# A change to a kernel

A Trainium2 kernel in raw Bass. Each change is traced through the code before it is run; then its result is given, and at the end why.

## The inputs

From the reference program:

~~~python
D_MODEL = 1024
BATCH = 1
SEQ = 1024
DEPTH = 1
DEC_BATCH = 8
DEC_SEQ = 1
PAST_LEN = 8192
PAGE_SIZE = 128
N_META = 16
RET_HEADS = 4
RET_HEAD_DIM = 128
RET_W = RET_HEADS * RET_HEAD_DIM
CONV_CH = D_MODEL - RET_W
CONV_WIDTH = 31
CHUNK = 128
ROPE_BASE = 10000.0
D_FF = ((8 * D_MODEL // 3 + 255) // 256) * 256
IN_COLS = 4 * RET_W + 2 * CONV_CH
EPS = 1e-6
kernel_name = "hymba_retnet_conformer_decode_step"
_drawn_inputs = setup_inputs
def setup_inputs(seed: int = 0) -> dict:
    key = jax.random.key(seed)
    ks = jax.random.split(key, 20)
    f32 = jnp.float32
    nrm = lambda k, shape, s: jax.random.normal(k, shape, f32) * s
    gain = lambda k: 1.0 + nrm(k, (DEPTH, D_MODEL), 0.05)
    return {
        "x_prompt": nrm(ks[0], (BATCH, SEQ, D_MODEL), 1.0),
        "x_sample": nrm(ks[1], (DEC_BATCH, DEC_SEQ, D_MODEL), 1.0),
        "state_ret": nrm(ks[2], (DEPTH, DEC_BATCH, RET_HEADS, RET_HEAD_DIM, RET_HEAD_DIM), 0.1),
        "state_conv": nrm(ks[3], (DEPTH, DEC_BATCH, CONV_WIDTH - 1, CONV_CH), 0.5),
        "meta_tokens": nrm(ks[4], (N_META, D_MODEL), 1.0),
        "norm_mix_pre": gain(ks[5]),
        "norm_mix_post": gain(ks[6]),
        "norm_ffn_pre": gain(ks[7]),
        "norm_ffn_post": gain(ks[8]),
        "w_in": nrm(ks[9], (DEPTH, D_MODEL, IN_COLS), D_MODEL ** -0.5),
        "conv_w": nrm(ks[10], (DEPTH, CONV_WIDTH, CONV_CH), CONV_WIDTH ** -0.5),
        "conv_b": nrm(ks[11], (DEPTH, CONV_CH), 0.02),
        "conv_ln_g": 1.0 + nrm(ks[12], (DEPTH, CONV_CH), 0.05),
        "conv_ln_b": nrm(ks[13], (DEPTH, CONV_CH), 0.02),
        "w_out": nrm(ks[14], (DEPTH, RET_W + CONV_CH, D_MODEL), (RET_W + CONV_CH) ** -0.5),
        "w_ffn_in": nrm(ks[15], (DEPTH, D_MODEL, 2 * D_FF), D_MODEL ** -0.5),
        "w_ffn_out": nrm(ks[16], (DEPTH, D_FF, D_MODEL), D_FF ** -0.5),
    }
def setup_inputs(seed=0):
    import zlib
    import numpy as np
    out = dict(_drawn_inputs(seed))
    spreads = {}
    factors = {'conv_ln_b': 4.899}
    for name, (base, spread) in spreads.items():
        noise = np.random.default_rng([zlib.crc32(name.encode()), seed]).standard_normal(out[name].shape)
        drawn = base * np.exp(spread * noise) if base else spread * noise
        out[name] = __import__('jax').numpy.asarray(drawn.astype(out[name].dtype))
    for name, factor in factors.items():
        out[name] = (out[name] * factor).astype(out[name].dtype)
    return out
~~~

## The kernel

This version passes the check below. Parts that the changes do not touch are left out, as marked.

~~~python
from contextlib import ExitStack
import concourse.bass as bass
from concourse import mybir
ALU = mybir.AluOpType
ACT = mybir.ActivationFunctionType
AX_X = mybir.AxisListType.X
F32 = mybir.dt.float32
F32R = mybir.dt.float32r
P = 128
D = 1024
SEQ = 1024
META = 16
NS = 8
H = 4
DH = 128
RW = H * DH
CC = D - RW
CT = CC // P
CW = 31
DFF = 2816
KT = D // P
# ... lines 22 to 26 left out
TILES = SEQ // P
IN_CHUNKS = [(0, 350), (350, 350), (700, T_IN - 700)]
OC = T_OUT // 3
OUT_CHUNKS = [(i * OC, OC) for i in range(3)]
UPAD = CW - 1
UCOLS = UPAD + T_IN
NG = DFF // (2 * P)
SLOTS = 4
FRAW = 3
FSLOTS = 6
N_IN = 24
# ... lines 38 to 44 stand in the diff
PAIRS = [(0, 2), (2, 4), (4, 6), (6, TILES)]
LEADS = 2
C_DECEND, C_DECMETA, C_EPS = 128, 132, 136
N_TAB = 140
def gammas():
    return [1.0 - 2.0 ** (-5.0 - h) for h in range(H)]
def build(nc, x_prompt, x_sample, state_ret, state_conv, meta, n_mix_pre, n_mix_post, n_ffn_pre,
          n_ffn_post, w_in, conv_w, conv_b, ln_g, ln_b, w_out, w_ffn_in, w_ffn_out,
          tab, tab_mask, tab_rope,
          y_prompt, y_sample, ret_prompt, conv_prompt, ret_sample, conv_sample):
    ctx = ExitStack()
    with ctx:
# ... lines 57 to 65 left out
        DD = C + SLOTS * 4096 + FSLOTS * 8192
# ... lines 67 to 106 left out
        sprod = at("sprod", [P, CT, NS, CW - 1], CTAIL + 10240)
# ... lines 108 to 114 left out
        u = at("u", [P, CT, UCOLS], DD)
        cacc = at("cacc", [P, 2, SEQ], DD + CT * UCOLS * 4)
        yn = at("yn", [P, 2, CC], DD + CT * UCOLS * 4)
        sg = at("sg", [P, 2, OC], DD + 5 * 4096)
        small = DD + CT * UCOLS * 4 + 2 * SEQ * 4
        t_sm = at("t_sm", [P, N_TAB], small)
        cw = at("cw", [P, CT, CW + 3], small + 608)
        ys = at("ys", [P, CT, NS], small + 1152)
        ysc = at("ysc", [P, CT, NS], small + 1280)
        st = at("st", [P, 160], small + 1408)
# ... lines 125 to 128 left out
        ident = t_sm[:, 0:P]
        last_u = R[0:CW - 1, 1].rearrange("p a n -> p (a n)")
        new_u = sqj[0:NS, :, :].rearrange("p a n -> p (a n)")
        ps = ctx.enter_context(nc.psum_tensor("ps", [P, 8, 512], F32))
# ... lines 133 to 142 left out
        s_ab, s_t1, s_vg = sem("ab_evacuated"), sem("qk_times_cos"), sem("vg_evacuated")
# ... lines 144 to 149 left out
        s_vTt, s_S, s_vtok, s_ktok, s_st, s_O, s_kv, s_R, s_sq, s_red, s_ovar, s_orstd, s_on, s_oT, s_ret, s_rhi, s_rlo = (
            sem(n) for n in ("v_transposed", "scores_done", "v_tok_done", "k_tok_done", "scores_masked", "o_done",
                             "kv_done", "R_done", "o_squared", "o_sumsq", "o_var", "o_rstd", "o_normed",
                             "oT_done", "ret_out", "ret_hi", "ret_lo"))
# ... lines 154 to 156 left out
        s_yT, s_bn, s_bna, s_lvar, s_lrstd, s_nm, s_yn, s_ynT, s_cs, s_chi, s_clo = (sem(n) for n in (
            "y_transposed", "bn_stats_done", "bn_aggr_done", "ln_var", "ln_rstd", "ln_shift", "y_normed",
            "yn_transposed", "conv_out", "conv_hi", "conv_lo"))
# ... lines 160 to 165 left out
        s_wojob, s_wo = sem("out_job_done"), sem("out_evacuated")
# ... lines 167 to 179 left out
        block = ctx.enter_context(nc.Block())
        def ffn_part(j, first):
            return (j % 2, j // 2) if first else divmod(j, 3)
        CREDIT_AB = 6
        def in_bank(r, c):
            return (r % 2) * 3 + c
        def three_pass(out, hi, lo, mhi, mlo, first, last):
            nc.tensor.matmul(out, hi, mhi, start=first, stop=False)
            nc.tensor.matmul(out, lo, mhi, start=False, stop=False)
            return nc.tensor.matmul(out, hi, mlo, start=False, stop=last)
# ... lines 190 to 198 stand in the diff
        def _(sp):
            sp.dma_start(t_sm[:, :], tab[:, :]).then_inc(s_tab, 16)
            sp.dma_start(gain_pre[:, :], n_mix_pre[0:1, :].to_broadcast([P, D])).then_inc(s_gpre, 16)
            w_in_v = w_in[0].rearrange("(k p) n -> p k n", p=P)
            w_out_v = w_out[0].rearrange("(k p) n -> p k n", p=P)
            w_gu_v = w_ffn_in[0].rearrange("(k p) n -> p k n", p=P)
            def load_unit(r, cols, done):
                sp.wait_ge(s_wlo, done)
                sp.dma_start(raw[:, r, :].rearrange("p (k n) -> p k n", k=KT), cols).then_inc(raw_in[r], 16)
            def load_ab(un):
# ... lines 209 to 227 left out
            sp.wait_ge(s_wlo, SLOTS + N_IN)
# ... lines 229 to 236 left out
            for r in range(SLOTS):
                sp.wait_ge(s_rsout[r], 16)
                sp.wait_ge(s_os, r + 1)
                load_unit(r, w_out_v[:, :, r * P:(r + 1) * P], N_IN + r + 1)
            sp.wait_ge(s_R, TILES + 1)
            sp.dma_start(ret_prompt[0, 0].rearrange("h d e -> d h e"), R[:, TILES % 2]).then_inc(s_rp, 16)
            for r in range(SLOTS):
                load_unit(r, w_out_v[:, :, (SLOTS + r) * P:(SLOTS + r + 1) * P], N_IN + SLOTS + r + 1)
# ... lines 245 to 252 left out
            sp.wait_ge(s_wlo, SLOTS + N_IN + N_OUT)
            with sp.Fori(0, NG) as g:
                for r in range(FSLOTS):
                    sp.wait_ge(f_wlo, FSLOTS * g + r + 1)
                    if r < 4:
                        src = w_gu_v[:, :, bass.ds(g * (2 * P) + (r // 2) * P + (r % 2) * DFF, P)]
                        dst = f_raw[:, r % FRAW, :].rearrange("p (k n) -> p k n", k=KT)
                    else:
                        src = w_ffn_out[0, bass.ds(g * (2 * P) + (r - 4) * P, P), :]
                        dst = f_raw[:, r % FRAW, :]
                    sp.dma_start(dst, src).then_inc(fraw_in[r % FRAW], 16)
            sp.wait_ge(s_up, 6 * NG)
            sp.dma_start(g_last[:, :], n_ffn_post[0:1, :].to_broadcast([P, D])).then_inc(s_glast, 16)
            for t in range(9):
# ... lines 267 to 271 left out
                dst = y_prompt[0, c0:c0 + n, :] if t < TILES else y_sample[:, 0, :]
# ... lines 273 to 279 left out
        def _(pool):
            g = nc.gpsimd
            def power(dst, src, wait, count, done):
                pool.wait_ge(wait, count)
                g.tensor_tensor(dst, src, nhalf[0:src.shape[0], 0:src.shape[1]], ALU.pow).then_inc(done, 1)
# ... lines 285 to 288 left out
            for t in range(9):
                n = rows_of(t)
                power(st[0:n, 20 + t:21 + t], st[0:n, 10 + t:11 + t], s_var, t + 1, s_rstd)
# ... lines 292 to 300 left out
            for j in range(24):
# ... lines 302 to 308 left out
                pool.wait_ge(s_t1, CREDIT_AB + j + 1)
# ... lines 310 to 313 left out
            def ln_power(n):
                m = P if n < TILES else NS
                q = 80 + 3 * (n % 2)
                power(st[0:m, q + 1:q + 2], st[0:m, q:q + 1], s_lvar, n + 1, s_lrstd)
            def conv_lo(i):
                pool.wait_ge(s_chi, i + 1)
                c = slice(PAIRS[i][0] * P, PAIRS[i][1] * P) if i < len(PAIRS) else slice(SEQ, T_OUT)
                src = u[:, :, META + c.start:META + c.stop] if i < len(PAIRS) else ys[:, :, :]
                g.tensor_tensor(mix_lo[:, H:KT, c], src, mix_hi[:, H:KT, c].bitcast(F32),
                                ALU.subtract).then_inc(s_clo, 1)
            gam = gammas()
            for hh in range(H):
                pool.wait_ge(s_state[hh], 16)
# ... lines 327 to 336 stand in the diff
            def mix_power(t):
                n = OUT_TILES[t][1]
                power(st[0:n, 114 + t:115 + t], st[0:n, 105 + t:106 + t], s_mvar, t + 1, s_mr)
            def h_power(t):
                n = OUT_TILES[t][1]
                power(st[0:n, 141 + t:142 + t], st[0:n, 132 + t:133 + t], s_hvar, t + 1, s_hr)
            def act_lo_part(i, j, first):
                f, c = ffn_part(j, first)
                c0, n = OUT_CHUNKS[c]
# ... lines 346 to 364 left out
            def out_power(t):
                n, q = OUT_TILES[t][1], 86 + 3 * (t % 2)
                power(st[0:n, q + 2:q + 3], st[0:n, q + 1:q + 2], s_fvar, t + 1, s_fr)
# ... lines 368 to 376 left out
        def _(act):
# ... lines 378 to 383 left out
            act.sem_inc(s_ab, CREDIT_AB)
            act.sem_inc(s_vg, CREDIT_AB)
            act.sem_inc(s_wo, CREDIT_AB)
            def x_square(t):
# ... lines 388 to 391 left out
                s.activation(junk0[0:n, :], x_st[0:n, t, :], ACT.Square,
                             accum_out=st[0:n, t:t + 1]).then_inc(s_ss, 1)
            def x_hi(t):
                act.wait_ge(s_xT, t + 1)
                src = ps2[:, 2 + t % 2, :].rearrange("p (k n) -> p k n", k=KT)
                if t == 0:
                    s.copy(xn_hi[:, :, 0:META], src[:, :, 0:META])
                    s.copy(xn_hi[:, :, META + SEQ:T_IN], src[:, :, META:META + NS]).then_inc(s_xhi, 1)
                else:
                    c0 = META + (t - 1) * P
                    s.copy(xn_hi[:, :, c0:c0 + P], src).then_inc(s_xhi, 1)
            def w_split_hi(n):
                act.wait_ge(raw_in[n % SLOTS], 16 * (n // SLOTS + 1))
                m = n - SLOTS
                if 0 <= m < N_IN - SLOTS:
                    act.wait_ge(s_job, 3 * (m + 1))
                if N_IN - SLOTS <= m < N_IN:
                    act.wait_ge(s_job, 3 * N_IN - SLOTS + m - (N_IN - SLOTS) + 1)
                elif m >= N_IN:
                    act.wait_ge(s_wojob, 2 * SLOTS + m - N_IN + 1)
                s.copy(w_hi[:, n % SLOTS, :], raw[:, n % SLOTS, :]).then_inc(s_whi, 1)
            x_square(0)
            x_square(1)
            for t in range(9):
# ... lines 416 to 418 left out
                if t in (2, 5):
                    w_split_hi(t // 3)
            act.wait_ge(s_cwT, 1)
            s.copy(cw[:, :, :], ps[:, 6, 0:CT * (CW + 3)].rearrange("p (a n) -> p a n", a=CT)).then_inc(s_cw, 1)
            def tap_product(k):
                w = CW - 1 - k
                win = u[:, 0, META + w:META + w + SEQ]
                if k == 0:
                    act.wait_ge(s_glu, 3)
                    s.activation(cacc[:, 1, :], win, ACT.Identity, bias=cw[:, 0, CW:CW + 1],
# ... lines 429 to 435 left out
            for un in range(N_IN - SLOTS):
                w_split_hi(un + LEADS)
# ... lines 438 to 440 left out
                for c, (c0, n) in enumerate(IN_CHUNKS):
# ... lines 442 to 444 left out
                    src = ps[:, in_bank(un, c), 0:n]
                    if kind == 0:
                        s.copy(u[:, r, UPAD + c0:UPAD + c0 + n], src).then_inc(s_ab, 1)
                    elif kind == 1:
                        if jg >= 2:
                            act.wait_ge(s_glu, jg - 1)
                        s.activation(swp[:, jg % 2, 0:n], src, ACT.Sigmoid).then_inc(s_ab, 1)
                    elif kind <= 3:
# ... lines 453 to 456 left out
                        s.copy(swp[0:64, j % 2, 0:n], src[64:128]).then_inc(s_sw, 1)
                        s.copy(swp[64:128, j % 2, 0:n], src[0:64]).then_inc(s_sw, 1)
                    else:
                        s.copy(vT[:, r, c0:c0 + n], src).then_inc(s_vg, 1)
                    if 2 <= un < 8:
                        tap_product(3 * (un - 2) + c)
                    elif 24 <= j < 48 and j % 2:
                        tap_product(18 + (j - 24) // 2)
                    elif j == 48:
                        tap_product(CW - 1)
            w_split_hi(N_IN - 2)
            w_split_hi(N_IN - 1)
            def g_silu(j):
                c0, n = IN_CHUNKS[j // H]
                act.wait_ge(s_job, 3 * (N_IN - SLOTS) + j + 1)
                act.wait_ge(s_rot, 24)
                s.activation(gT[:, j % H, c0:c0 + n], ps[:, 6, 0:n], ACT.Silu).then_inc(s_vg, 1)
# ... lines 474 to 484 left out
            def ret_hi(i):
                a, b = PAIRS[i]
                act.wait_ge(s_ret, b)
                s.copy(mix_hi[:, 0:H, a * P:b * P], gT[:, :, META + a * P:META + b * P]).then_inc(s_rhi, 1)
            def conv_hi(i):
                c = slice(PAIRS[i][0] * P, PAIRS[i][1] * P) if i < len(PAIRS) else slice(SEQ, T_OUT)
                if i == 0:
                    act.wait_ge(s_job, 3 * N_IN)
                act.wait_ge(s_cs, CT * (PAIRS[i][1] if i < len(PAIRS) else TILES + 1))
                src = u[:, :, META + c.start:META + c.stop] if i < len(PAIRS) else ys[:, :, :]
# ... lines 495 to 502 stand in the diff
                m = P if n < TILES else NS
                q = 80 + 3 * (n % 2)
                act.wait_ge(s_nm, n + 1)
                if n >= 2:
                    act.wait_ge(s_ynT, n - 1)
# ... lines 508 to 514 stand in the diff
                c0 = META + n * P
                act.wait_ge(s_ynT, n + 1)
                for ct in range(CT):
                    dst = u[:, ct, c0:c0 + P] if n < TILES else ys[:, ct, :]
                    s.activation(dst, ps[:, 7, ct * P:ct * P + m], ACT.Silu,
                                 bias=cw[:, ct, CW + 2:CW + 3], scale=cw[:, ct, CW + 1:CW + 2]).then_inc(s_cs, 1)
            g_silu(1)
            v_tok(0)
# ... lines 523 to 530 stand in the diff
                if n == 0:
                    act.wait_ge(s_csout, 32)
                if n >= 1:
# ... lines 534 to 581 stand in the diff
            def mix_sum(t):
                n = OUT_TILES[t][1]
                act.wait_ge(s_mT, t + 1)
                if t == 1:
                    act.wait_ge(s_mss, 1)
                elif t >= 2:
                    act.wait_ge(s_hss, t - 1)
                s.activation(sq3[0:n, :], ps2[0:n, 2, :], ACT.Square,
                             accum_out=st[0:n, 96 + t:97 + t]).then_inc(s_mss, 1)
            def h_sum(t):
# ... lines 592 to 596 left out
                s.activation(sq3[0:n, :], h[t][0:n, :], ACT.Square,
                             accum_out=st[0:n, 123 + t:124 + t]).then_inc(s_hss, 1)
            def xf_split_hi(t):
                c0, n = OUT_TILES[t]
                act.wait_ge(s_hT, t + 1)
                src = ps2[:, 3, :].rearrange("p (k n) -> p k n", k=KT)
                for i in range(2):
                    s.copy(xf_his[i][:, :, c0:c0 + n], src[:, 4 * i:4 * i + 4, 0:n]).then_inc(s_fhi, 1)
# ... lines 605 to 613 left out
            act.wait_ge(s_wlo, SLOTS + N_IN + N_OUT)
            for t in range(11):
                for i in MIX_STEPS[t][0]:
                    wo_evac(i)
# ... lines 618 to 621 left out
                if t == 5:
                    for l in range(5, 9):
                        c0, n = OUT_TILES[l]
                        src = x_prompt[0, c0:c0 + n, :] if l < TILES else x_sample[:, 0, :]
                        act.dma_start(h[l][0:n, :], src).then_inc(s_h_in[l], 16)
# ... lines 627 to 632 left out
                for i in {3: (0,), 4: (1, 2), 5: (3,)}.get(t, ()):
# ... lines 634 to 658 left out
            for t in range(9):
# ... lines 660 to 663 left out
                s.activation(sq_last[0:n, :], ps2[0:n, t % 2, :], ACT.Square,
                             accum_out=st[0:n, 86 + 3 * (t % 2):87 + 3 * (t % 2)]).then_inc(s_fss, 1)
        @block.vector
        def _(dve):
            v = nc.vector
            dve.sem_inc(s_wlo, SLOTS)
            dve.sem_inc(s_t1, CREDIT_AB)
# ... lines 671 to 673 left out
            def x_var(t):
                n = rows_of(t)
                dve.wait_ge(s_ss, t + 1)
                v.tensor_scalar(st[0:n, 10 + t:11 + t], st[0:n, t:t + 1], 1.0 / D, EPS,
                                ALU.mult, ALU.add).then_inc(s_var, 1)
            def x_scale(t):
# ... lines 680 to 683 left out
                v.scalar_tensor_tensor(out=xs_st[0:n, t % 3, :], in0=x_st[0:n, t, :],
                                       scalar=st[0:n, 20 + t:21 + t], in1=gain_pre[0:n, :],
                                       op0=ALU.mult, op1=ALU.mult).then_inc(s_xs, 1)
            def x_lo(t):
                dve.wait_ge(s_xhi, t + 1)
                src = ps2[:, 2 + t % 2, :].rearrange("p (k n) -> p k n", k=KT)
                if t == 0:
                    v.tensor_tensor(xn_lo[:, :, 0:META], src[:, :, 0:META],
                                    xn_hi[:, :, 0:META].bitcast(F32), ALU.subtract)
                    v.tensor_tensor(xn_lo[:, :, META + SEQ:T_IN], src[:, :, META:META + NS],
                                    xn_hi[:, :, META + SEQ:T_IN].bitcast(F32), ALU.subtract).then_inc(s_xlo, 1)
                else:
                    c0 = META + (t - 1) * P
                    v.tensor_tensor(xn_lo[:, :, c0:c0 + P], src, xn_hi[:, :, c0:c0 + P].bitcast(F32),
                                    ALU.subtract).then_inc(s_xlo, 1)
            def w_split_lo(n):
                dve.wait_ge(s_whi, n + 1)
                v.tensor_tensor(w_lo[:, n % SLOTS, :], raw[:, n % SLOTS, :],
                                w_hi[:, n % SLOTS, :].bitcast(F32), ALU.subtract).then_inc(s_wlo, 1)
            def conv_tap(k):
                ct, w = 1 + k // CW, CW - 1 - k % CW
                win = u[:, ct, META + w:META + w + SEQ]
                if k >= 1:
                    dve.wait_ge(s_tap, k)
                if w == CW - 1:
                    dve.wait_ge(s_glu, 3 * (ct + 1))
                    v.tensor_scalar(cacc[:, 0, :], win, cw[:, ct, w:w + 1], cw[:, ct, CW:CW + 1],
                                    ALU.mult, ALU.add).then_inc(s_tap, 1)
                else:
                    v.scalar_tensor_tensor(out=win if w == 0 else cacc[:, 0, :], in0=win,
                                           scalar=cw[:, ct, w:w + 1], in1=cacc[:, 0, :],
# ... lines 715 to 717 left out
            for t in range(9):
# ... lines 719 to 723 left out
                if t in (3, 6):
                    w_split_lo(t // 3 - 1)
            x_lo(8)
            def sample_taps():
                dve.wait_ge(s_cw, 1)
                dve.wait_ge(s_scT, 1)
                for ct in range(CT):
                    for j in range(2):
                        src = ps[:, 6 + ct // 2, (ct % 2) * 240 + j * 120:(ct % 2) * 240 + (j + 1) * 120]
                        v.tensor_tensor(sprod[:, ct, 4 * j:4 * j + 4, :], src.rearrange("p (b w) -> p b w", b=4),
                                        cw[:, ct, 0:CW - 1].unsqueeze(1).to_broadcast([P, 4, CW - 1]),
# ... lines 735 to 738 left out
                v.tensor_tensor(ysc[:, :, :], ysc[:, :, :],
                                cw[:, :, CW:CW + 1].to_broadcast([P, CT, NS]), ALU.add).then_inc(s_ysc, 1)
            tap = 0
            for un in range(N_IN - SLOTS):
                w_split_lo(un + LEADS)
# ... lines 744 to 748 left out
                for c, (c0, n) in enumerate(IN_CHUNKS):
                    j = 3 * un + c
                    jg = 3 * r + c
                    if kind == 1:
                        dve.wait_ge(s_ab, CREDIT_AB + j + 1)
# ... lines 754 to 757 left out
                    elif kind in (2, 3):
# ... lines 759 to 766 left out
                    if un == 7 and c == 2:
                        dve.wait_ge(s_glu, 12)
                        dve.wait_ge(s_ysc, 1)
                        for ct in range(CT):
                            v.scalar_tensor_tensor(out=ys[:, ct, :], in0=u[:, ct, UPAD + META + SEQ:UCOLS],
                                                   scalar=cw[:, ct, CW - 1:CW], in1=ysc[:, ct, :],
# ... lines 773 to 777 left out
            w_split_lo(N_IN - 2)
            w_split_lo(N_IN - 1)
# ... lines 780 to 787 left out
            def state_update(b):
# ... lines 789 to 791 left out
                for hh in range(H):
                    sv = state_sb[:, hh, b, :]
                    ins = v.scalar_tensor_tensor(out=sv, in0=ps[:, 7, hh * DH:(hh + 1) * DH],
                                                 scalar=kcol[:, hh, b:b + 1], in1=sv, op0=ALU.mult, op1=ALU.add)
                ins.then_inc(s_vbd, 1)
            def mask_scores(n):
                dve.wait_ge(s_S, n + 1)
                if n == 0:
                    dve.wait_ge(s_kv, 1)
# ... lines 801 to 809 left out
            def ret_out(n):
                c0 = META + n * P
                dve.wait_ge(s_oT, n + 1)
                dve.wait_ge(s_vg, CREDIT_AB + 12 + (4 if c0 + P <= IN_CHUNKS[1][0] else 8 if c0 + P <= IN_CHUNKS[2][0] else 12))
                gg = gT[:, :, c0:c0 + P]
                v.tensor_tensor(gg, ps[:, 1, :].rearrange("p (a n) -> p a n", a=H), gg, ALU.mult).then_inc(s_ret, 1)
            def ret_lo(i):
                a, b = PAIRS[i]
                dve.wait_ge(s_rhi, i + 1)
                v.tensor_tensor(mix_lo[:, 0:H, a * P:b * P], gT[:, :, META + a * P:META + b * P],
                                mix_hi[:, 0:H, a * P:b * P].bitcast(F32), ALU.subtract).then_inc(s_rlo, 1)
# ... lines 821 to 827 stand in the diff
                q = 80 + 3 * (n % 2)
                if n >= 2:
                    dve.wait_ge(s_yn, n - 1)
                v.tensor_scalar(st[0:m, q:q + 1], st[0:m, 79:80], 1.0, EPS, ALU.mult, ALU.add).then_inc(s_lvar, 1)
            def ln_shift(n):
                m = P if n < TILES else NS
                q = 80 + 3 * (n % 2)
                dve.wait_ge(s_lrstd, n + 1)
                v.tensor_scalar(st[0:m, q + 2:q + 3], st[0:m, 78:79], st[0:m, q + 1:q + 2], -1.0,
                                ALU.mult, ALU.mult).then_inc(s_nm, 1)
            dve.wait_ge(s_kv, 1)
            v.tensor_copy(R[:, 0], ps[:, 4, :].rearrange("p (a n) -> p a n", a=H)).then_inc(s_R, 1)
            mask_scores(0)
            k_tok(0)
            gam = gammas()
            for n in range(TILES):
# ... lines 844 to 849 stand in the diff
                v.tensor_reduce(st[:, 24:28], sqj[:, :, :], AX_X, ALU.add).then_inc(s_red, 1)
                dve.wait_ge(s_red, n + 1)
                v.scalar_tensor_tensor(out=st[:, 28:32], in0=st[:, 24:28], scalar=1.0 / DH,
                                       in1=t_sm[:, C_EPS:C_EPS + H], op0=ALU.mult, op1=ALU.add).then_inc(s_ovar, 1)
                dve.wait_ge(s_kv, n + 2)
                dve.wait_ge(s_R, n + 1)
                if n == 0:
                    dve.wait_ge(s_cpout, 16)
                for hh in range(H):
                    ins = v.scalar_tensor_tensor(out=R[:, (n + 1) % 2, hh, :], in0=R[:, n % 2, hh, :],
                                                 scalar=gam[hh] ** P, in1=ps[:, 4, hh * DH:(hh + 1) * DH],
                                                 op0=ALU.mult, op1=ALU.add)
                ins.then_inc(s_R, 1)
                dve.wait_ge(s_orstd, n + 1)
# ... lines 864 to 887 stand in the diff
            ret_lo(3)
            dve.wait_ge(s_osb, 1)
            v.tensor_tensor(osT[:, :, :], ps[:, 5, 2 * P:2 * P + H * NS].rearrange("p (a n) -> p a n", a=H),
                            gT[:, :, META + SEQ:T_IN], ALU.mult).then_inc(s_osg, 1)
            dve.wait_ge(s_oshi, 1)
            v.tensor_tensor(mix_lo[:, 0:H, SEQ:T_OUT], osT[:, :, :], mix_hi[:, 0:H, SEQ:T_OUT].bitcast(F32),
                            ALU.subtract).then_inc(s_oslo, 1)
            def f_split_lo(slot, raw_slot, count):
                dve.wait_ge(f_whi, count)
# ... lines 897 to 899 left out
            for n in range(N_IN + SLOTS, N_IN + N_OUT):
                w_split_lo(n)
            dve.wait_ge(s_gains, 32)
            def mix_var(t):
                n = OUT_TILES[t][1]
                dve.wait_ge(s_mss, t + 1)
                v.tensor_scalar(st[0:n, 105 + t:106 + t], st[0:n, 96 + t:97 + t], 1.0 / D, EPS,
                                ALU.mult, ALU.add).then_inc(s_mvar, 1)
            def mix_scale(t):
# ... lines 909 to 912 left out
                v.scalar_tensor_tensor(out=m_sc[0:n, :], in0=ps2[0:n, 2, :],
                                       scalar=st[0:n, 114 + t:115 + t], in1=gain_mp[0:n, :],
                                       op0=ALU.mult, op1=ALU.mult).then_inc(s_mg, 1)
            def h_var(t):
                n = OUT_TILES[t][1]
                dve.wait_ge(s_hss, t + 1)
                v.tensor_scalar(st[0:n, 132 + t:133 + t], st[0:n, 123 + t:124 + t], 1.0 / D, EPS,
                                ALU.mult, ALU.add).then_inc(s_hvar, 1)
            def h_scale(t):
# ... lines 922 to 925 left out
                v.scalar_tensor_tensor(out=h_sc[0:n, :], in0=h[t][0:n, :],
                                       scalar=st[0:n, 141 + t:142 + t], in1=gain_fp[0:n, :],
                                       op0=ALU.mult, op1=ALU.mult).then_inc(s_hs, 1)
            def xf_split_lo(t):
                c0, n = OUT_TILES[t]
                src = ps2[:, 3, :].rearrange("p (k n) -> p k n", k=KT)
                for i in range(2):
                    dve.wait_ge(s_fhi, 2 * t + 2)
                    v.tensor_tensor(xf_lo[:, 4 * i:4 * i + 4, c0:c0 + n], src[:, 4 * i:4 * i + 4, 0:n],
# ... lines 935 to 939 left out
            for t in range(11):
# ... lines 941 to 952 left out
                for i in {3: (0,), 4: (1, 2), 5: (3,)}.get(t, ()):
                    f_split_lo(i, i % FRAW, i + 1)
            product(0, 2)
            def out_var(t):
                n, q = OUT_TILES[t][1], 86 + 3 * (t % 2)
                dve.wait_ge(s_fss, t + 1)
                v.tensor_scalar(st[0:n, q + 1:q + 2], st[0:n, q:q + 1], 1.0 / D, EPS,
                                ALU.mult, ALU.add).then_inc(s_fvar, 1)
            def out_scale(t):
# ... lines 962 to 964 left out
                v.scalar_tensor_tensor(out=o_last[0:n, t, :], in0=ps2[0:n, t % 2, :], scalar=st[0:n, q + 2:q + 3],
# ... lines 966 to 1009 left out
        def _(pe):
            mm = nc.tensor.matmul
            tr = pe.transpose
            pe.sem_inc(s_down, 24)
            pe.wait_ge(s_tab, 16)
            def x_tile(t):
# ... lines 1016 to 1019 left out
                for k in range(KT):
                    ins = tr(ps2[:, 2 + t % 2, k * P:k * P + n], xs_st[0:n, t % 3, k * P:(k + 1) * P], ident[0:n, 0:n])
# ... lines 1022 to 1052 left out
            for ct in range(CT):
                ins = tr(ps[:, 6, ct * (CW + 3):(ct + 1) * (CW + 3)], cwrows[:, ct * P:(ct + 1) * P],
                         ident[0:CW + 3, 0:CW + 3])
# ... lines 1056 to 1059 left out
            for ct in range(CT):
                for j in range(2):
                    o = (ct % 2) * 240 + j * 120
                    ins = tr(ps[:, 6 + ct // 2, o:o + 120], sconv[:, j, ct * P:(ct + 1) * P], ident[0:120, 0:120])
# ... lines 1064 to 1068 left out
            project(4, 5, (s_t1, 24), s_vg, IN_CHUNKS, xn_hi, xn_lo, s_job)
            def g_job(j):
                r, (c0, n) = j % H, IN_CHUNKS[j // H]
                if j < H:
                    pe.wait_ge(s_wlo, SLOTS + N_IN - SLOTS + r + 1)
                if j >= 1:
                    pe.wait_ge(s_vg, CREDIT_AB + 12 + j)
# ... lines 1076 to 1080 left out
            pe.wait_ge(s_vg, CREDIT_AB + 12)
            pe.wait_ge(s_rot, 24)
            for hh in range(H):
                tr(ps[0:META, 0, hh * DH:(hh + 1) * DH], vT[:, hh, 0:META], ident)
                tr(ps[0:META, 1, hh * DH:(hh + 1) * DH], kT[:, hh, 0:META], ident)
                tr(ps[0:NS, 2, hh * DH:(hh + 1) * DH], vT[:, hh, META + SEQ:T_IN], ident)
                tr(ps[0:CW - 1, 4, hh * P:(hh + 1) * P], u[:, hh, META + SEQ:META + SEQ + UPAD], ident)
                ins = tr(ps[0:NS, 5, hh * P:(hh + 1) * P], u[:, hh, UPAD + META + SEQ:UCOLS], ident)
            ins.then_inc(s_smT, 1)
            g_job(1)
            def kv(ins_k, ins_v, rows):
                for hh in range(H):
                    ins = mm(ps[:, 4, hh * DH:(hh + 1) * DH], ins_k[0:rows, hh, :], ins_v[0:rows, hh, :],
                             start=True, stop=True)
                ins.then_inc(s_kv, 1)
            def load_chunk(n):
# ... lines 1097 to 1101 left out
                for hh in range(H):
                    ins = tr(ps[:, 0, hh * DH:(hh + 1) * DH], vT[:, hh, c], ident)
# ... lines 1104 to 1107 left out
                elif n < 3:
# ... lines 1109 to 1111 left out
                for hh in range(H):
                    tr(ps[:, 1, hh * DH:(hh + 1) * DH], kT[:, hh, c], ident)
                if n >= 1:
                    pe.wait_ge(s_st, n)
                for hh in range(H):
                    ins = mm(ps[:, 2, hh * P:(hh + 1) * P], kT[:, hh, c], qT[:, hh, c],
                             start=True, stop=True)
                ins.then_inc(s_S, 1)
            def o_back(n):
                c = slice(META + n * P, META + (n + 1) * P)
                pe.wait_ge(s_on, n + 1)
                pe.wait_ge(s_ktok, min(n + 3, TILES))
                if n >= 1:
                    pe.wait_ge(s_ret, n)
                for hh in range(H):
                    ins = tr(ps[:, 1, hh * P:(hh + 1) * P], qT[:, hh, c], ident)
                ins.then_inc(s_oT, 1)
            def v_spread(b):
                if b % 2 == 0:
                    pe.wait_ge(s_vs, 1)
                    pe.wait_ge(s_cs, CT * (b // 2 + 1))
                else:
                    pe.wait_ge(s_yn, (b + 1) // 2 + 1)
                mm(ps[:, 7, :], ident[0:NS, b:b + 1].to_broadcast([NS, P]), v_s[:, :, :],
                   start=True, stop=True).then_inc(s_vb, 1)
            def y_tok(n):
                m = P if n < TILES else NS
                if n == 0:
                    pe.wait_ge(s_tap, TAPS)
                    pe.wait_ge(s_ptap, CW - 1)
# ... lines 1142 to 1162 stand in the diff
            def sample_o(hh):
                if hh == 0:
                    pe.wait_ge(s_vbd, NS)
                    pe.wait_ge(s_on, 4)
                for b in range(NS):
                    ins = mm(ps[:, 5, hh * NS + b:hh * NS + b + 1], state_sb[:, hh, b, :],
                             qT[:, hh, META + SEQ + b:META + SEQ + b + 1], start=True, stop=True)
                ins.then_inc(s_os, 1)
            def out_job(i):
                turn, (c, r) = i // 12, divmod(i % 12, SLOTS)
                c0, n = OUT_CHUNKS[c]
                if c == 0:
                    pe.wait_ge(s_wlo, SLOTS + N_IN + SLOTS * turn + r + 1)
                if i >= 16:
                    pe.wait_ge(s_wo, CREDIT_AB + i - 3)
# ... lines 1178 to 1185 stand in the diff
                if i < 12 and r == 0:
                    last = (2, 3, 4)[c]
                    pe.wait_ge(s_clo, last + (c == 2))
                    pe.wait_ge(s_rlo, last)
                    if c == 2:
                        pe.wait_ge(s_oslo, 1)
                for k in range(KT):
                    ins = three_pass(ps[:, out_bank(i), 0:n], w_hi[:, r, k * P:(k + 1) * P],
                                     w_lo[:, r, k * P:(k + 1) * P], mix_hi[:, k, c0:c0 + n],
                                     mix_lo[:, k, c0:c0 + n], k == 0, k == KT - 1)
                ins.then_inc(s_wojob, 1)
            pe.wait_ge(s_km, 1)
            pe.wait_ge(s_vm, 1)
            pe.wait_ge(s_smc, 2)
            kv(ST[:, 1], ST[:, 0], META)
            load_chunk(0)
            for n in range(TILES):
                c = slice(META + n * P, META + (n + 1) * P)
# ... lines 1204 to 1214 stand in the diff
                    v_spread(2 * n - 2)
                pe.wait_ge(s_st, n + 1)
                pe.wait_ge(s_vtok, n + 1)
                pe.wait_ge(s_R, n + 1)
                if n == 0:
                    pe.wait_ge(s_smc, 2)
                if n >= 2:
                    pe.wait_ge(s_on, n - 1 if n < 5 else n)
                for hh in range(H):
                    out = ps[:, o_bank(n), hh * DH:(hh + 1) * DH]
                    mm(out, ST[:, n % 2, hh, :], vT[:, hh, c], start=True, stop=False)
                    ins = mm(out, qT[:, hh, c], R[:, n % 2, hh, :], start=False, stop=True)
                ins.then_inc(s_O, 1)
# ... lines 1228 to 1258 stand in the diff
                pe.wait_ge(s_wo, CREDIT_AB + 12 + 4 * (1 if t < 2 else 2 if t < 5 else 3))
                if t >= 1:
                    pe.wait_ge(s_mg, t)
                for k in range(KT):
                    ins = tr(ps2[0:n, 2, k * P:(k + 1) * P], mixT[:, k, c0:c0 + n], ident)
                ins.then_inc(s_mT, 1)
            def h_back(t):
                n = OUT_TILES[t][1]
                pe.wait_ge(s_hs, t + 1)
                if t >= 1:
                    pe.wait_ge(s_flo, 2 * t)
                for k in range(KT):
                    ins = tr(ps2[:, 3, k * P:k * P + n], h_sc[0:n, k * P:(k + 1) * P], ident[0:n, 0:n])
                ins.then_inc(s_hT, 1)
            def gate_up_job(i, j, first, parts=(0, 1)):
# ... lines 1274 to 1276 left out
                if first:
                    pe.wait_ge(s_flo, (6, 12, 18)[c])
                    if j < 2:
                        pe.wait_ge(s_wo, CREDIT_AB + 24)
# ... lines 1281 to 1288 left out
            for t in range(11):
                out_jobs, ffn_jobs = MIX_STEPS[t]
                for i in out_jobs:
                    out_job(i)
# ... lines 1293 to 1298 left out
            def out_tile(t):
# ... lines 1300 to 1303 left out
                for k in range(KT):
                    ins = tr(ps2[0:n, t % 2, k * P:(k + 1) * P], ffn_acc[:, k, c0:c0 + n], ident)
# ... lines 1306 to 1372 left out
~~~

## The check

Each version is built for the chip and then run in the instruction-level simulator with its race detector on. The run must end, and the outputs must be finite and agree with the reference within bounds. A version can fail by a data race, a semaphore race, a deadlock, NaN or inf, wrong values, a read of memory that it has not written, or a refusal by the build. The simulator fills memory that was never written with NaN and refuses most reads of bytes that still belong to an earlier tile.

## Change 1, to the kernel above

~~~diff
--- before.py
+++ after.py
@@ -38,7 +38,6 @@
 N_OUT = 8
 TAPS = (CT - 1) * CW
 OUT_TILES = [(i * P, P) for i in range(TILES)] + [(SEQ, NS)]
-LN_STEPS = [(0,), (1,), (2,), (3,), (4,), (5,), (6, 7), (8,)]
 MIX_STEPS = [((12, 13, 14, 15, 16), ()), ((17,), ()), ((18, 19, 20), ()), ((21,), ()), ((22,), ()), ((23,), ()),
              ((), ((0, 0),)), ((), ((0, 1),)), ((), ((1, 0),)), ((), ((1, 1),)), ((), ((2, 0), (2, 1)))]
 DVE_ADDS = (4, 6, 8)
@@ -190,9 +189,7 @@
         def o_bank(n):
             return 3 + 2 * (n % 2) if n < 4 else 3
         def out_bank(i):
-            return 2 * (i % 2) if i < 12 else i % 4
-        def y_bank(t):
-            return 7 if t < 5 else 6
+            return 6 if i < 4 else 2 * (i % 2) if i < 12 else i % 4
         def rows_of(t):
             return META + NS if t == 0 else P
         @block.sync
@@ -327,10 +324,10 @@
                 g.tensor_scalar(state_sb[:, hh], state_sb[:, hh], gam[hh], None, ALU.mult).then_inc(s_sgam, 1)
             for n in range(TILES):
                 power(st[:, 32:36], st[:, 28:32], s_ovar, n + 1, s_orstd)
-                for t in LN_STEPS[n]:
-                    ln_power(t)
-                if n >= 5:
-                    conv_lo(n - 5)
+                ln_power(n)
+                for i in {5: (0, 1), 7: (2,)}.get(n, ()):
+                    conv_lo(i)
+            ln_power(8)
             conv_lo(3)
             power(st[0:H * NS, 61:62], st[0:H * NS, 60:61], s_osvar, 1, s_osr)
             conv_lo(4)
@@ -495,8 +492,7 @@
                 s.copy(mix_hi[:, H:KT, c], src).then_inc(s_chi, 1)
             def wo_evac(i):
                 c0, w = OUT_CHUNKS[i % 12 // SLOTS]
-                if i == 0:
-                    act.wait_ge(s_kv, TILES + 1)
+                act.wait_ge(s_kv, TILES - 1 if i < 2 else TILES + 1)
                 act.wait_ge(s_wojob, i + 1)
                 s.copy(mixT[:, i // 12 * SLOTS + i % SLOTS, c0:c0 + w], ps[:, out_bank(i), 0:w]).then_inc(s_wo, 1)
             def y_norm(n):
@@ -508,7 +504,7 @@
                 if n == 0:
                     act.wait_ge(s_tap, TAPS)
                     act.wait_ge(s_ptap, CW - 1)
-                s.activation(yn[0:m, n % 2, :], ps[0:m, y_bank(n), :], ACT.Identity,
+                s.activation(yn[0:m, n % 2, :], ps[0:m, 7, :], ACT.Identity,
                              bias=st[0:m, q + 2:q + 3], scale=st[0:m, q + 1:q + 2]).then_inc(s_yn, 1)
             def y_silu(n):
                 m = P if n < TILES else NS
@@ -523,8 +519,12 @@
             for n in range(TILES):
                 if n + 1 < TILES:
                     v_tok(n + 1)
+                if n == 6:
+                    w_split_hi(N_IN)
+                if n == 7:
+                    wo_evac(1)
                 if n >= 1:
-                    y_silu(LN_STEPS[n][0] - 1)
+                    y_silu(n - 1)
                 if n < 5:
                     g_silu(2 * n + 2)
                 act.wait_ge(s_O, n + 1)
@@ -534,48 +534,50 @@
                     act.wait_ge(s_red, n)
                 s.activation(sqj[:, :, :], ps[:, o_bank(n), :].rearrange("p (a n) -> p a n", a=H),
                              ACT.Square).then_inc(s_sq, 1)
-                y_norm(LN_STEPS[n][0])
+                if n == 6:
+                    wo_evac(0)
+                    w_split_hi(N_IN + 1)
+                if n == 7:
+                    w_split_hi(N_IN + 2)
+                    conv_hi(2)
+                    wo_evac(2)
+                y_norm(n)
                 if n < 5:
                     g_silu(2 * n + 3)
                 if n == 5:
                     conv_hi(0)
                     ret_hi(0)
-                if n == 6:
                     conv_hi(1)
-                    y_silu(6)
-                    y_norm(7)
                     ret_hi(1)
-                    w_split_hi(N_IN)
-            conv_hi(2)
-            w_split_hi(N_IN + 1)
-            wo_evac(0)
+                if n == 7:
+                    w_split_hi(N_IN + 3)
+                    ret_hi(2)
+                    wo_evac(3)
+            y_silu(7)
+            y_norm(8)
+            wo_evac(4)
             y_silu(8)
-            ret_hi(2)
-            w_split_hi(N_IN + 2)
-            wo_evac(1)
             act.wait_ge(s_os, H)
             s.copy(osT[:, :, :], ps[:, 5, 0:H * NS].rearrange("p (a n) -> p a n", a=H)).then_inc(s_osc, 1)
-            w_split_hi(N_IN + 3)
-            wo_evac(2)
             conv_hi(3)
             conv_hi(4)
+            wo_evac(5)
             act.wait_ge(s_osT, 1)
             s.activation(ost[:, :], ps[0:H * NS, 5, P:2 * P], ACT.Square,
                          accum_out=st[0:H * NS, 59:60]).then_inc(s_ossq, 1)
-            wo_evac(3)
             ret_hi(3)
+            wo_evac(6)
             act.wait_ge(s_osr, 1)
             s.activation(ost[:, :], ps[0:H * NS, 5, P:2 * P], ACT.Copy,
                          scale=st[0:H * NS, 61:62]).then_inc(s_osn, 1)
-            wo_evac(4)
-            wo_evac(5)
+            wo_evac(7)
             act.wait_ge(s_osg, 1)
             s.copy(mix_hi[:, 0:H, SEQ:T_OUT], osT[:, :, :]).then_inc(s_oshi, 1)
             def f_split_hi_first(r):
                 act.wait_ge(fraw_in[r % FRAW], 16 * (r // FRAW + 1))
                 act.wait_ge(s_wojob, 5 * SLOTS + r + 1)
                 s.copy(w_hi[:, r, :], f_raw[:, r % FRAW, :]).then_inc(f_whi, 1)
-            for i in range(6, 3 * SLOTS):
+            for i in range(2 * SLOTS, 3 * SLOTS):
                 wo_evac(i)
                 if i >= 2 * SLOTS:
                     w_split_hi(N_IN + i - SLOTS)
@@ -821,7 +823,7 @@
             def ln_stats(n):
                 m = P if n < TILES else NS
                 dve.wait_ge(s_yT, n + 1)
-                v.bn_stats(st[0:m, 72:78], ps[0:m, y_bank(n), :]).then_inc(s_bn, 1)
+                v.bn_stats(st[0:m, 72:78], ps[0:m, 7, :]).then_inc(s_bn, 1)
                 dve.wait_ge(s_bn, n + 1)
                 v.bn_aggr(st[0:m, 78:80], st[0:m, 72:78]).then_inc(s_bna, 1)
                 dve.wait_ge(s_bna, n + 1)
@@ -844,6 +846,8 @@
                 if n + 1 < TILES:
                     mask_scores(n + 1)
                     k_tok(n + 1)
+                if n == 6:
+                    w_split_lo(N_IN)
                 if 1 <= n < 5:
                     state_update(2 * n - 2)
                 dve.wait_ge(s_sq, n + 1)
@@ -864,24 +868,25 @@
                 c0 = META + n * P
                 v.tensor_tensor(qT[:, :, c0:c0 + P], ps[:, o_bank(n), :].rearrange("p (a n) -> p a n", a=H),
                                 st[:, 32:36].unsqueeze(2).to_broadcast([P, H, DH]), ALU.mult).then_inc(s_on, 1)
-                ln_stats(LN_STEPS[n][0])
-                ln_shift(LN_STEPS[n][0])
+                if n == 7:
+                    w_split_lo(N_IN + 2)
+                ln_stats(n)
+                ln_shift(n)
                 if 1 <= n < 5:
                     state_update(2 * n - 1)
                 if n >= 1:
                     ret_out(n - 1)
                 if n == 5:
                     ret_lo(0)
+                    ret_lo(1)
                 if n == 6:
-                    ln_stats(7)
-                    ln_shift(7)
-                    ret_lo(1)
-                    w_split_lo(N_IN)
-            w_split_lo(N_IN + 1)
-            ret_lo(2)
-            w_split_lo(N_IN + 2)
+                    w_split_lo(N_IN + 1)
+                if n == 7:
+                    w_split_lo(N_IN + 3)
+                    ret_lo(2)
+            ln_stats(8)
+            ln_shift(8)
             ret_out(TILES - 1)
-            w_split_lo(N_IN + 3)
             dve.wait_ge(s_ossq, 1)
             v.tensor_scalar(st[0:H * NS, 60:61], st[0:H * NS, 59:60], 1.0 / DH, EPS,
                             ALU.mult, ALU.add).then_inc(s_osvar, 1)
@@ -1142,21 +1147,17 @@
                     pe.wait_ge(s_ysd, CT)
                 elif n < 5:
                     pe.wait_ge(s_vbd, 2 * n - 1)
-                elif n == 5:
-                    pe.wait_ge(s_vg, CREDIT_AB + 24)
                 else:
-                    pe.wait_ge(s_yn, n)
+                    pe.wait_ge(s_cs, CT * n)
                 for ct in range(CT):
                     src = u[:, ct, META + n * P:META + (n + 1) * P] if n < TILES else ys[:, ct, :]
-                    ins = tr(ps[0:m, y_bank(n), ct * P:(ct + 1) * P], src, ident)
+                    ins = tr(ps[0:m, 7, ct * P:(ct + 1) * P], src, ident)
                 ins.then_inc(s_yT, 1)
             def y_back(n):
                 m = P if n < TILES else NS
                 pe.wait_ge(s_yn, n + 1)
                 if 1 <= n < 5:
                     pe.wait_ge(s_vbd, 2 * n)
-                elif n >= 5:
-                    pe.wait_ge(s_cs, CT * n)
                 for ct in range(CT):
                     ins = tr(ps[:, 7, ct * P:ct * P + m], yn[0:m, n % 2, ct * P:(ct + 1) * P], ident[0:m, 0:m])
                 ins.then_inc(s_ynT, 1)
@@ -1178,8 +1179,12 @@
                 elif i >= 12:
                     pe.wait_ge(s_wo, CREDIT_AB + (11 if i < 14 else 12))
                 elif i == 0:
+                    pe.wait_ge(s_vg, CREDIT_AB + 24)
+                elif i < 4:
+                    pe.wait_ge(s_wo, CREDIT_AB + i)
+                elif i == 4:
                     pe.wait_ge(s_vtok, TILES)
-                elif i == 1:
+                elif i == 5:
                     pe.wait_ge(s_st, TILES)
                 else:
                     pe.wait_ge(s_wo, CREDIT_AB + i - 1)
@@ -1204,11 +1209,7 @@
                 if n + 1 < TILES:
                     load_chunk(n + 1)
                 if n >= 1:
-                    y_back(LN_STEPS[n][0] - 1)
-                if n == 6:
-                    sample_o(2)
-                if n == 7:
-                    out_job(0)
+                    y_back(n - 1)
                 if n < 5:
                     g_job(2 * n + 2)
                 if 1 <= n < 5:
@@ -1228,31 +1229,32 @@
                 pe.wait_ge(s_ktok, n + 1)
                 kv(kT[:, :, c], vT[:, :, c], P)
                 if n == 5:
-                    sample_o(0)
-                y_tok(LN_STEPS[n][0])
-                if n == 5:
-                    sample_o(1)
+                    for hh in range(H):
+                        sample_o(hh)
+                if n >= 6:
+                    out_job(2 * n - 12)
+                y_tok(n)
                 if n < 5:
                     g_job(2 * n + 3)
                 if 1 <= n < 5:
                     v_spread(2 * n - 1)
                 if n >= 1:
                     o_back(n - 1)
-                if n == 6:
-                    sample_o(3)
-                    y_back(6)
-                    y_tok(7)
-            out_job(1)
+                if n >= 6:
+                    out_job(2 * n - 11)
+            y_back(7)
+            y_tok(8)
+            out_job(4)
             y_back(8)
-            out_job(2)
             o_back(TILES - 1)
+            out_job(5)
             pe.wait_ge(s_osc, 1)
             tr(ps[0:H * NS, 5, P:2 * P], osT[:, :, :].rearrange("p a n -> p (a n)"), ident).then_inc(s_osT, 1)
-            out_job(3)
-            out_job(4)
+            out_job(6)
+            out_job(7)
             pe.wait_ge(s_osn, 1)
             tr(ps[:, 5, 2 * P:2 * P + H * NS], ost[:, :], ident[0:H * NS, 0:H * NS]).then_inc(s_osb, 1)
-            for i in range(5, 3 * SLOTS):
+            for i in range(8, 3 * SLOTS):
                 out_job(i)
             def mix_back(t):
                 c0, n = OUT_TILES[t]
~~~

### Trace

1. The hunks, in diff order.
   - `LN_STEPS` goes, and with it its index (6, 7).
   - `y_bank` goes, so y always uses bank 7. `out_bank` gives bank 6 for i < 4, then 0/2, then i % 4.
   - Pool: `ln_power(n)` each trip; `conv_lo(0)`, `conv_lo(1)` at n=5; `conv_lo(2)` at n=7; `ln_power(8)` after the loop.
   - ACT: `wo_evac` waits `s_kv` 7 for i < 2, else 9. Hi splits 24..27, `wo_evac(0..3)`, `conv_hi` and `ret_hi` move into trips 5..7, and the tail is re-ordered.
   - DVE: `ln_stats` reads bank 7. Lo splits 24..27, `ret_lo(1)` and `ret_lo(2)` move in. Tile 8 follows the loop.
   - PE: `y_tok` n ≥ 5 waits `s_cs` CT*n, and `y_back` n ≥ 5 loses its `s_cs` wait. `out_job` waits are new for i < 6. `sample_o(0..3)` all run at n=5, and `out_job(0..3)` at n=6 and 7.

2. Bank 7. Does y_tok(n) overwrite data still being read? PE runs y_back(n-1) and then y_tok(n). y_tok(5) needs `s_cs` 20, which is y_silu(0..4), the last readers on ACT. The last state_update read is `s_vbd` 8, waited by y_back(4) earlier on PE. y_tok(6) needs 24, y_tok(7) 28, y_tok(8) 32. y_back(n) overwrites the same bank after `pe.wait_ge(s_yn, n + 1)`. y_norm(n) follows `s_nm`, which follows ln_stats(n) on DVE, so both readers are finished. The removed `s_cs` wait in y_back guarded bank 7 against y_silu(n-1); the new y_tok wait now covers it.

3. Bank 6. Its earlier user near the end is g_silu. out_job(0) waits `s_vg` CREDIT_AB + 24, that is 12 v copies plus 12 g_silu. out_job(1..3) wait `s_wo` 6+1, 6+2 and 6+3, so each follows the evacuation of the previous one. Width 344 fits 512 columns. This closes.

4. Banks 0 and 2. out_job(4) goes to bank 0 after `s_vtok` 8, and out_job(5) to bank 2 after `s_st` 8. For i = 6..11 the wait is CREDIT_AB + i - 1, covering evacuation i-2, the same bank. out_job(12) waits 11 evacuations, and i=10 was the last on bank 0. Closed.

5. Bank 5. sample_o at n=5 writes columns 0:32. `o_bank` gives bank 5 for n=1 and 3 only, and trips from 4 on use bank 3. `s_on` 4 covers DVE's read of trip 3, and ACT's square came before it through the s_sq chain. `s_vbd` 8 comes from state_update(7) at DVE n=4, fed by v_spread(7) at PE n=4. No wait points forward.

6. Weights. w_split_hi(24): m=20, `s_job` ≥ 3*24-4+0+1 = 69, which is g_job(8), the last user of slot 0; splits 25, 26 and 27 need 70, 71 and 72. All g_jobs end at n=4. SP loads slot r after `s_os` r+1, available from PE n=5. Lines 229 to 236, SP's earlier work, are left out. out_job(r) needs `s_wlo` 29+r, met by w_split_lo(24+r).

7. Deadlock, trip 6. ACT: v_tok(7), split 24, y_silu(5), s_O, square, wo_evac(0), split 25, y_norm(6). DVE: scores, k_tok, lo 24, R and o work, ln_stats(6), ln_shift(6), ret_out(5), lo 25. PE: load_chunk(7), y_back(5), O, kv(6), out_job(0), y_tok(6), o_back(5), out_job(1).
   out_job(0) needs lo 24, `s_clo` 2 and `s_rlo` 2. The latter come from trip 5: conv_hi(1) needs `s_cs` 16 and 20 exist; ret_hi(1) needs `s_ret` 4, given at DVE n=4. wo_evac(0) then frees split 25. lo 25 waits on ret_out(5), which waits on o_back(5), issued before out_job(1). No cycle.

8. Trip 7. ACT: wo_evac(1) (out_job(1), previous trip), y_silu(6), s_O 8, square, split 26, conv_hi(2) with `s_cs` 24 of 28, wo_evac(2), y_norm(7), split 27, ret_hi(2), wo_evac(3). DVE does lo 26 before ln_stats(7), and PE's out_job(2) precedes y_tok(7), so that is consistent. lo 27 follows ret_out(6), fed by o_back(6), and out_job(3) comes last. Pool's conv_lo(2) needs `s_chi` 3, and conv_hi(2) precedes y_norm(7). No cycle.

9. The tail. PE: y_back(7), y_tok(8), out_job(4), y_back(8), o_back(7), out_job(5), then `s_osc`. ACT: y_silu(7), y_norm(8), wo_evac(4), y_silu(8), osT copy. y_norm(8) needs ln_shift(8), which needs ln_power(8), with no wait on ret_out(7). out_job(4) needs `s_clo` 3 and `s_rlo` 3, both from trip 7. out_job(6) needs evacuation 4, and out_job(7) evacuation 5; ACT does evacuation 5 before waiting for `s_osT`. wo_evac(7) sits after the osn copy, and PE issues out_job(7) before waiting for `s_osn`. out_job(8) needs evacuation 6, `s_clo` 5, `s_rlo` 4 and `s_oslo`; oshi follows wo_evac(7), already fed. The loops then run from 8 to 11 on both engines. Closed.

10. Operand coverage. out_job(0..3) reads mix columns 0:344, inside pairs 0 and 1 (0:512). Chunk 1 ends at 688, below 768 (three pairs), with last=3. Chunk 2 takes everything. `mix_hi` is written first by conv_hi(0) behind `s_job` 72, and ret_hi follows it on ACT. This closes.

11. LN statistics. Order 0..8 is unchanged, so the counts for `s_yT`, `s_lvar`, `s_lrstd`, `s_nm` and `s_yn` still match. Slot q = 80+3*(n%2) is reused after `s_yn` n-1, and `yn` after `s_ynT` n-1. ln_stats(n+1) follows ln_shift(n) on DVE and overwrites columns 78:80 only after `s_bn` of its own bn_stats. Closed.

12. The weakened wait: `act.wait_ge(s_kv, TILES - 1 if i < 2 else TILES + 1)`. The old code held every write of `mixT` until all nine kv groups were done, which suggests that `mixT` lies over kT or vT. wo_evac(0) and wo_evac(1) now write `mixT[:, 0:2, 0:344]` while kv(7), and O(7) reading vT of tile 7, may still be pending. PE order gives kv(6) done at `s_wojob` 1, so everything but tile 7 is safe. Would the written bytes touch tile 7 (columns 912:1040 of each 1048-wide head)? Row 0 spans 1376 bytes from the base. Row 1 starts 4128 bytes in, against a head pitch of 4192 bytes. If the bases coincided, row 1 would cover the last 16 columns of head 0, eight of them in tile 7, which kv(7) reads. With a base at least 64 bytes into a head, low in it, it would not. The address of `mixT` is in left-out lines, so this stays open.

13. Weighing. Banks, credits, weight slots and the order of waits all close by hand, and no deadlock or unwritten read appears. The riskiest new access is wo_evac(1) writing `mixT` row 1 before kv(7). Its split by i < 2 singles out those two evacuations, and nothing printed shows an overlap. If it fails, a data race on those bytes is the likely form. The forecast is a pass, with that reservation.

Verdict before the run: it passes the check (chance of passing: 64 in 100).

### Result

The version failed with a data race.

~~~text
RaceCondition: Single-core race (core 0)
READ(kT_59) without proper synchronization with prior op WRITE(mixT_66) which is Activation instruction #239, but this READ is only synchronized with Activation instructions through #238.
Prior Instruction I-1291 : ACT TensorCopy wait:S[out_job_done]>=2 out=[dt.float32@mixT_66_set+1032:[[8256, 128], [1, 344]]] in=[dt.float32@ps_set+3072:[[4096, 128], [1, 344]]]  update:S[out_evacuated]++1
Current Instruction I-5173 :  PE Matmult wait:S[k_tok_done]>=8 out=[dt.float32@ps_set+2048:[[4096, 128], [1, 128]]] in=[dt.float32@vT_60_set+912:[[4192, 128], [1, 128]], dt.float32@kT_59_set+912:[[4192, 128], [1, 128]]] start_tensor_calc=True stop_tensor_calc=True tile_size=(128, 128) tile_position=(0, 0) 
~~~

## Trying a fix

Step 12 already found this fault: the write `mixT_66_set+1032` of `wo_evac(1)` is unordered with the read `kT_59_set+912` of `kv(7)`. Changed line: the `s_kv` wait. Job 1 must wait for nine groups; job 0 touches only elements 0:344 and keeps seven.

~~~diff
--- before.py
+++ after.py
@@ -493,5 +493,5 @@
             def wo_evac(i):
                 c0, w = OUT_CHUNKS[i % 12 // SLOTS]
-                act.wait_ge(s_kv, TILES - 1 if i < 2 else TILES + 1)
+                act.wait_ge(s_kv, TILES - 1 if i == 0 else TILES + 1)
                 act.wait_ge(s_wojob, i + 1)
                 s.copy(mixT[:, i // 12 * SLOTS + i % SLOTS, c0:c0 + w], ps[:, out_bank(i), 0:w]).then_inc(s_wo, 1)
~~~

`wo_evac(1)` now follows `kv(7)`. On PE, `kv(7)` needs `y_norm(6)` and results that DVE and ACT give in trip 6, and it precedes `out_job(2)`, the first job that needs evacuation 1. ACT can therefore wait at the head of trip 7 without a cycle. No count or bank changes. Rows 2 and 3 already wait for nine groups. The remaining risk is a later overlap in left-out addresses that the first message hid. Chance of passing: 88 in 100.

The patched version passed the check.

The patched version passes, so the run bears out the order that the patch adds; it was not run on a chip. It cures the fault and keeps `wo_evac(0)` at seven groups. It gives up the overlap of `wo_evac(1)`, and of `y_silu(6)` and the square of trip 7 behind it on ACT, with `kv(7)`.

## Why change 1 failed

The rule is the kernel's own guard. Before the change evacuation 0 waited for `s_kv` 9, and in-order ACT put every later `mixT` write behind it, `wo_evac(1)` included. A chip would be exposed too: the Trainium skill's architecture page says that the engines run in parallel and synchronize only through semaphores, so tile 7's keys could be overwritten and the final `R` spoiled.

The trace in hindsight. Step 12 reached the right place and even the eight shared columns, then left it open, so the words "already found this fault" in the section on the fix say too much; step 13 went wrong. "Its split by i < 2 singles out those two evacuations, and nothing printed shows an overlap" took the author's choice of rows as evidence that they were safe.

The printed code argued the other way. The removed wait made the first `mixT` write follow kv(7). That has no purpose for bank 0, the old target, and points at `mixT` lying over the keys or values. A common base was the natural guess, and no wait of `wo_evac(1)` covers kv(7), so a race should have been forecast.

Steps 7 and 8 hold: neither trip has a cycle. The patched version's pass bears out that the longer wait adds none.

To carry over. When a wait that guards a buffer's first write is lowered for some rows, compute each row's element range on the likely shared base against the reads that the lower count no longer covers and that no other wait orders before the write. Treat the old full wait as evidence of the overlap.
